# A change to a kernel

A Trainium2 kernel in Tile for eight cores. Each change is traced through the code before it is run; then its result is given, and at the end why.

## The inputs

From the reference program:

~~~python
D_MODEL = 1024
BATCH = 1
SEQ = 256
DEPTH = 1
PLE_DIM = 256
MOBA_HEADS = 8
MOBA_HEAD_DIM = 64
MOBA_BLOCK = 256
MOBA_TOPK = 3
MOBA_Q_CHUNK = 32
ROPE_THETA = 500000.0
PARTIAL_ROT = MOBA_HEAD_DIM // 4
MOBA_W = MOBA_HEADS * MOBA_HEAD_DIM
MLA_HEADS = 8
MLA_Q_LORA = 512
MLA_KV_LORA = 256
MLA_NOPE = 64
MLA_ROPE = 32
MLA_V = 64
MLA_QK = MLA_NOPE + MLA_ROPE
MLA_ROPE_THETA = 10000.0
ATTN_Q_BLOCK = 128
PEER_HEADS = 8
PEER_N_KEYS = 128
PEER_N_EXPERTS = PEER_N_KEYS * PEER_N_KEYS
PEER_KEY_DIM = 256
PEER_TOPK = 16
PEER_TOKEN_CHUNK = 128
N_BRANCH = 2
IN_SPLITS = [MOBA_W, 2 * MOBA_W, 3 * MOBA_W, 3 * MOBA_W + MLA_Q_LORA,
             3 * MOBA_W + MLA_Q_LORA + MLA_KV_LORA,
             3 * MOBA_W + MLA_Q_LORA + MLA_KV_LORA + MLA_ROPE,
             3 * MOBA_W + MLA_Q_LORA + MLA_KV_LORA + MLA_ROPE + D_MODEL]
IN_COLS = 3 * MOBA_W + MLA_Q_LORA + MLA_KV_LORA + MLA_ROPE + N_BRANCH * D_MODEL
DEEPNORM_ALPHA = (2.0 * DEPTH) ** 0.25
NEG_INF = -1e30
def setup_float32(seed: int = 0) -> dict:
    key = jax.random.key(0)
    ks = jax.random.split(key, 24)
    f32 = jnp.float32
    L, D = DEPTH, D_MODEL
    def nrm(k, shape, scale):
        return jax.random.normal(k, shape, f32) * scale
    return {
        "x": nrm(ks[0], (BATCH, SEQ, D), 1.0),
        "p": nrm(ks[1], (DEPTH, BATCH, SEQ, PLE_DIM), 1.0),
        "w_in": nrm(ks[2], (L, D, IN_COLS), D ** -0.5),
        "b_gates": nrm(ks[3], (L, N_BRANCH, D), 0.02),
        "mla_q_norm": 1.0 + nrm(ks[4], (L, MLA_Q_LORA), 0.02),
        "w_q_up": nrm(ks[5], (L, MLA_Q_LORA, MLA_HEADS * MLA_QK), MLA_Q_LORA ** -0.5),
        "mla_kv_norm": 1.0 + nrm(ks[6], (L, MLA_KV_LORA), 0.02),
        "w_kv_up": nrm(ks[7], (L, MLA_KV_LORA, MLA_HEADS * (MLA_NOPE + MLA_V)), MLA_KV_LORA ** -0.5),
        "w_branch_moba": nrm(ks[8], (L, MOBA_W, D), MOBA_W ** -0.5),
        "w_branch_mla": nrm(ks[9], (L, MLA_HEADS * MLA_V, D), (MLA_HEADS * MLA_V) ** -0.5),
        "w_out": nrm(ks[10], (L, D, D), D ** -0.5 * DEEPNORM_BETA),
        "ln1_g": 1.0 + nrm(ks[11], (L, D), 0.02),
        "ln1_b": nrm(ks[12], (L, D), 0.02),
        "peer_w_q": nrm(ks[13], (L, D, PEER_HEADS * PEER_KEY_DIM), D ** -0.5),
        "peer_sub_keys": nrm(ks[14], (L, PEER_HEADS, 2, PEER_N_KEYS, PEER_KEY_DIM // 2), (PEER_KEY_DIM // 2) ** -0.5),
        "peer_u": nrm(ks[15], (L, PEER_N_EXPERTS, D), D ** -0.5),
        "peer_v": nrm(ks[16], (L, PEER_N_EXPERTS, D), DEEPNORM_BETA),
        "w_ple_proj": nrm(ks[17], (L, PLE_DIM, D), PLE_DIM ** -0.5 * DEEPNORM_BETA),
        "w_ple_gate": nrm(ks[18], (L, D, D), D ** -0.5),
        "b_ple_gate": nrm(ks[19], (L, D), 0.02),
        "ln2_g": 1.0 + nrm(ks[20], (L, D), 0.02),
        "ln2_b": nrm(ks[21], (L, D), 0.02),
    }
def setup_float32(seed=0):
    import zlib
    import numpy as np
    out = dict(_drawn_inputs(seed))
    spreads = {}
    factors = {'b_gates': 8.0,
     'mla_q_norm': 7.383,
     'mla_kv_norm': 5.68,
     'b_ple_gate': 30.446,
     'ln2_g': 8.792,
     'ln2_b': 8.126}
    for name, (base, spread) in spreads.items():
        noise = np.random.default_rng([zlib.crc32(name.encode()), seed]).standard_normal(out[name].shape)
        drawn = base * np.exp(spread * noise) if base else spread * noise
        out[name] = __import__('jax').numpy.asarray(drawn.astype(out[name].dtype))
    for name, factor in factors.items():
        out[name] = (out[name] * factor).astype(out[name].dtype)
    return out
def setup_inputs():
    return {k: jnp.asarray(v).astype(jnp.bfloat16) for k, v in setup_float32(0).items()}
~~~

## The kernel

This version passes the check below. Parts that the changes do not touch are left out, as marked.

~~~python
import numpy as np
from concourse import mybir, bass
from concourse.kernels.custom_comms import mesh
from concourse.masks import make_identity
BF = mybir.dt.bfloat16
F32 = mybir.dt.float32
I32 = mybir.dt.int32
A = mybir.AluOpType
AF = mybir.ActivationFunctionType
AX = mybir.AxisListType
ET = mybir.EngineType
G8 = [list(range(8))]
MESH = ("core_a", "core_b", "hbm")
ALPHA = 2.0 ** 0.25
# ... lines 15 to 41 left out
def kernel(tc, ins, outs):
    nc = tc.nc
    cst_d = nc.inline_tensor(_consts(), name="cst")
    cp, sp = _rope(16, 500000.0)
    cm, sm = _rope(32, 10000.0)
    tabp_d = nc.inline_tensor(np.concatenate([cp, sp], 0), name="tabp")
    tabm_d = nc.inline_tensor(np.concatenate([cm, sm], 0), name="tabm")
    V, S, T, P = nc.vector, nc.scalar, nc.tensor, nc.gpsimd
    dma = nc.sync.dma_start
    def rows(ap, p=128):
        return ap.rearrange("(c p) n -> p c n", p=p)
    def after(inst, on):
        tc.add_manual_dep(inst.ins, on.ins.name,
                          mybir.DependencyInfo(mybir.DependencyClass.Sync, mybir.DependencyReason.DATA), reason="pace")
    def exchange(out, in_, reading=False, **word):
        with tc.collective(replica_groups=G8, shared_outs=[out], shared_ins=[in_] if reading else [], sems=1) as cc:
            (recv,) = cc.sems
            inc = cc.remote_dma_broadcast_einops(out, in_, remote_sem=recv, **word)
            trig = cc.last_trigger
            cc.wait_inc(recv, inc, acquire=[out], acquire_for_writing=[in_] if reading else [])
        return trig
# ... lines 63 to 76 stand in the diff
        for n in range(2):
            dma(out=x[:, n, :], in_=ins["x"][0, 128 * n:128 * n + 128, :])
# ... lines 79 to 97 stand in the diff
        tabp = p1.tile([128, 256], F32, name="tabp")
        P.memset(tabp[0:80, :], 0.0)
        dma(out=tabp[0:16, :], in_=tabp_d[0:16, :])
# ... lines 101 to 239 stand in the diff
                T.matmul(pqk[0:80, b, :], wqk[:, c, 80 * b:80 * b + 80], xT[:, c, :], start=c == 0, stop=c == 7)
        qk = p1.tile([64, 2, 256], BF, name="qk")
        tq = p1.tile([80, 2, 256], F32, name="tq")
# ... lines 243 to 248 stand in the diff
            T.matmul(ps[:], qT[:, 128 * n:128 * n + 128], kT[:, 0:N], start=True, stop=True)
            s = p1.tile([128, N], F32, name=f"s{nm_}{n}")
            st = p1.tile([128, 4], F32, name=f"st{nm_}{n}")
            V.tensor_tensor_reduce(s[:], ps[:], mask[n], scale, 3e38, A.add, A.min, st[:, 0:1])
            S.activation(s[:], s[:], AF.Exp, bias=st[:, 0:1], scale=-1.0, accum_out=st[:, 1:2])
            return s, st
        def flip(s, st, n, nm_):
            V.reciprocal(st[:, 2:3], st[:, 1:2])
            dg = p1.tile([128, 128], F32, name=f"dg{nm_}{n}")
            V.tensor_scalar(dg[:], idf, st[:, 2:3], None, A.mult)
            pp = mm([128, n + 1, 128])
            for k in range(n + 1):
                T.matmul(pp[:, k, :], s[:, 128 * k:128 * k + 128], dg[:], start=True, stop=True)
# ... lines 262 to 286 stand in the diff
            values(pya, 0, lambda k: va[:, k, :], pTa[n], n)
# ... lines 288 to 296 stand in the diff
                T.matmul(pg[:, b, :], wg[:, c, 128 * b:128 * b + 128], xT[:, c, :], start=c == 0, stop=c == 7)
# ... lines 298 to 333 stand in the diff
        pmx = mm([128, 256])
        for hl in range(2):
            for r in range(8):
# ... lines 337 to 408 stand in the diff
            sc2 = p2.tile([128, 4, 128], F32, name="sc2")
            tv = p2.tile([128, 4, 16], F32, name="tv")
            for k in range(4):
                V.max(tv[:, k, 0:8], scf[:, k, :])
            for k in range(4):
                V.match_replace(sc2[:, k, :], tv[:, k, 0:8], scf[:, k, :], -3e38)
            for k in range(4):
                V.max(tv[:, k, 8:16], sc2[:, k, :])
            cand = p2.tile([128, 2, NCAND], F32, name="cand")
            cand2 = p2.tile([128, 2, NCAND], F32, name="cand2")
            code = p2.tile([128, 2, NCAND], I32, name="code")
            tix = p2.tile([128, 4, 16], I32, name="tix")
            def regions(f, dst, src):
                sv = src.rearrange("p (h q) a -> p h q a", h=2)
                for (a0, na, b0, nb, o) in ((0, 2, 0, 16, 0), (2, 14, 0, 2, 32), (2, 3, 2, 3, 60)):
                    for hh in range(2):
                        f(dst[:, hh, o:o + na * nb].rearrange("p (a b) -> p a b", b=nb),
                          sv[:, hh, 0, a0:a0 + na].unsqueeze(2).to_broadcast([128, na, nb]),
                          sv[:, hh, 1, b0:b0 + nb].unsqueeze(1).to_broadcast([128, na, nb]))
            regions(lambda o, a, b: V.tensor_tensor(o, a, b, A.add), cand, tv[:])
            bv = p2.tile([128, 2, 16], F32, name="bv")
# ... lines 430 to 432 left out
            V.tensor_scalar(nb_[:], bv[:, :, 0], -1.0, None, A.mult)
            ex = p2.tile([128, 2, NCAND], F32, name="ex")
            for hh in range(2):
                S.activation(ex[:, hh, :], cand[:, hh, :], AF.Exp, bias=nb_[:, hh:hh + 1])
            S.activation(dum[:], eps[:, 0:1], AF.Gelu)
# ... lines 438 to 441 left out
            V.tensor_scalar(tix[:], tv[:].bitcast(I32), 127, None, A.bitwise_and)
            regions(lambda o, a, b: V.scalar_tensor_tensor(o, a, 128.0, b, A.mult, A.add), code, tix[:])
            for hh in range(2):
                V.scalar_tensor_tensor(ex[:, hh, :], cand[:, hh, :], bv[:, hh, 15:16], ex[:, hh, :], A.is_ge, A.mult)
            pk = p2.tile([128, 2, NCAND], I32, name="pk")
            V.scalar_tensor_tensor(pk[:], ex[:].bitcast(I32), -16384, code[:], A.bitwise_and, A.bitwise_or)
            pkf = pk[:].bitcast(F32)
            gv = p2.tile([128, 2, 16], F32, name="gv")
            for hh in range(2):
                V.max(gv[:, hh, 0:8], pkf[:, hh, :])
            for hh in range(2):
                V.match_replace(cand2[:, hh, :], gv[:, hh, 0:8], pkf[:, hh, :], -1.0)
# ... lines 454 to 471 stand in the diff
                Am = poh.tile([128, 128, 8], BF, name="Am", tag="Am")
                V.tensor_tensor(Bm[:], iota8[:], tt[:, 1, sl].unsqueeze(1).to_broadcast([128, 128, 8]), A.is_equal)
                V.tensor_tensor(Am[:], iota8[:], tt[:, 0, sl].unsqueeze(1).to_broadcast([128, 128, 8]), A.is_equal)
                V.tensor_tensor(Am[:], Am[:], tt[:, 2, sl].unsqueeze(1).to_broadcast([128, 128, 8]), A.mult)
                return Bm, Am
            gs = [p2.tile([128, 8, 16, 16], BF, name=f"gs{n}") for n in range(2)]
            gr = [p2.tile([128, 8, 16, 16], BF, name=f"gr{n}") for n in range(2)]
            W = [p2.tile([128, 16, 8, 16], BF, name=f"W{n}") for n in range(2)]
            def dense(c, oh):
                Bm, Am = oh
                for k in range(2):
                    pG = mm([128, 4, 128])
                    for b in range(4):
                        T.matmul(pG[:, b, :], Bm[:, :, 4 * k + b], Am[:, :, 4 * k + b], start=True, stop=True)
                    o = 8 * (c % 2) + 4 * k
                    S.copy(gs[c // 2][:, :, :, o:o + 4], pG[:].rearrange("p t (s i) -> p s i t", s=8))
            def send(n):
                return exchange(gr[n][:].rearrange("p r i t -> p r (i t)"), gs[n][:].rearrange("p r i t -> p r (i t)"),
                                rearrange="R P S F -> S P R F")
            def weigh(n):
# ... lines 492 to 515 stand in the diff
                after(load_v(k), t0)
            wpg = p2.tile([128, 8, 1024], BF, name="wpg")
            for k in range(2):
                after(dma(out=wpg[:, 4 * k:4 * k + 4, :], in_=rows(ins["w_ple_gate"][0, 512 * k:512 * k + 512, :])), t1)
            wpp = p2.tile([128, 2, 1024], BF, name="wpp")
# ... lines 521 to 532 stand in the diff
            for n in range(2):
                po = [mm([128, 512]) for _ in range(2)]
                for i in range(16):
                    lw = W[n][:, i].rearrange("p r t -> p (r t)")
                    for d in range(2):
                        T.matmul(po[d][:], lw, vt[:, i, 512 * d:512 * d + 512], start=i == 0, stop=i == 15)
                part = p2.tile([128, 1024], BF, name=f"part{n}")
                V.tensor_copy(part[:, 0:512], po[0][:])
                S.copy(part[:, 512:1024], po[1][:])
                mesh.tile_mesh_reducescatter_device(tc, z[64 * n:64 * n + 64, :], part[:], "R (S p) (q f) -> S (q p) f",
                                                    sizes=dict(S=8, q=4), replica_groups=G8)
            ppo = pst.tile([128, 2, 32], BF, name="ppo", tag="pt")
            for c in range(2):
                T.transpose(ppo[:, c, :], pow_[:, 128 * c:128 * c + 128], idb[0:32, 0:32])
            poT = p2.tile([128, 2, 32], BF, name="poT")
            V.tensor_copy(poT[:], ppo[:])
            ppp = mm([128, 256])
            for c in range(2):
                for q in range(4):
                    T.matmul(ppp[32 * q:32 * q + 32, :], poT[:, c, :], wpp[:, c, 256 * q:256 * q + 256], start=c == 0, stop=c == 1)
            pph = p2.tile([128, 256], F32, name="pph")
            S.mul(pph[:], ppp[:], 0.5)
            pgt = mm([128, 256])
            T.matmul(pgt[:], sel_b[:], lnr[:, 4, :], start=True, stop=False)
            pz = mm([128, 256])
            T.matmul(pz[:], perm[:], z[:], start=True, stop=True)
            r = p2.tile([128, 256], F32, name="r")
            V.scalar_tensor_tensor(r[:], h[:], ALPHA, pz[:], A.mult, A.add)
            prT = mm([128, 2, 128])
            for j in range(2):
                T.transpose(prT[:, j, :], r[:, 128 * j:128 * j + 128], idf)
            rT = p2.tile([128, 2, 128], BF, name="rT")
            V.tensor_copy(rT[:], prT[:])
            for m in range(8):
                for q in range(4):
                    T.matmul(pgt[32 * q:32 * q + 32, :], rT[:, m % 2, 32 * (m // 2):32 * (m // 2) + 32],
# ... lines 569 to 575 stand in the diff
            V.scalar_tensor_tensor(r2[:], gz[:], 1.0, r[:], A.mult, A.add, accum_out=l2[:, 0:1])
            ob = p2.tile([128, 256], BF, name="ob")
            layer_norm(ob[:], r2, l2, 2, "2", p2)
            oall = p2.tile([128, 8, 256], BF, name="oall")
            exchange(oall[:], ob[:], repeat="R p f -> S p R f")
            ov = outs[0][0].rearrange("(r t) (q f) -> q t r f", r=8, q=4)
            for q in range(4):
                dma(out=ov[q], in_=oall[32 * q:32 * q + 32])
~~~

## The check

Each version is built for the chip and then run in the instruction-level simulator with its race detector on. The run must end, and the outputs must be finite and agree with the reference within bounds. A version can fail by a data race, a semaphore race, a deadlock, NaN or inf, wrong values, a read of memory that it has not written, or a refusal by the build. The simulator fills memory that was never written with NaN and refuses most reads of bytes that still belong to an earlier tile. Tile gives a tile its slot at its first write; tiles of one tag take their slots in the order in which the code first writes them, while other ready work may be reordered; a deadlock over slots is found when the kernel is built.

## Change 1, to the kernel above

~~~diff
--- before.py
+++ after.py
@@ -63,14 +63,12 @@
     with (
         tc.manual_schedule(engines={ET.PE, ET.DVE, ET.Activation, ET.SP}),
         tc.sbuf_pool(name="p0", bufs=1) as p0,
-        tc.sbuf_pool(name="un", bufs=4) as pun,
+        tc.sbuf_pool(name="un", bufs=6) as pun,
         tc.psum_pool(name="pst", bufs=2) as pst,
         tc.psum_pool(name="psm", bufs=6) as psm,
     ):
         def mm(shape):
             return psm.tile(shape, F32, name="mm", tag="mm")
-        r1p = tc.sbuf_pool(name="r1", bufs=1)
-        r1 = r1p.__enter__()
         p1p = tc.sbuf_pool(name="p1", bufs=1)
         p1 = p1p.__enter__()
         x = p1.tile([128, 2, 1024], BF, name="x")
@@ -79,19 +77,17 @@
         win = ins["w_in"]
         wk = p1.tile([128, 8, 320], BF, name="wk")
         dma(out=wk[:, :, 0:288], in_=rows(win[0, :, 2048:2336]))
-        wkv_b = p1.tile([128, 2, 128], BF, name="wkv_b")
-        dma(out=wkv_b[:], in_=rows(ins["w_kv_up"][0]))
+        pid = nc.sync.partition_id()
+        xs = p1.tile([32, 1024], BF, name="xs")
+        dma(out=xs[:], in_=ins["x"][0, bass.ds(pid * 32, 32), :])
+        tabo = p1.tile([128, 32], F32, name="tabo")
+        dma(out=tabo[64:128, :], in_=tabm_d[:, bass.ds(pid * 32, 32)])
         gn_b = p1.tile([128, 6], BF, name="gn_b")
         dma(out=gn_b[:, 0:4], in_=ins["mla_q_norm"][0].rearrange("(c p) -> p c", p=128))
         dma(out=gn_b[:, 4:6], in_=ins["mla_kv_norm"][0].rearrange("(c p) -> p c", p=128))
         wc = p1.tile([128, 8, 512], BF, name="wc")
         for k in range(2):
             dma(out=wc[:, :, 256 * k:256 * k + 256], in_=rows(win[0, :, 1536 + 256 * k:1792 + 256 * k]))
-        pid = nc.sync.partition_id()
-        wqu_b = p1.tile([128, 4, 96], BF, name="wqu_b")
-        dma(out=wqu_b[:], in_=rows(ins["w_q_up"][0]))
-        tabm = p1.tile([128, 256], F32, name="tabm")
-        dma(out=tabm[64:128, :], in_=tabm_d[:])
         wqk = p1.tile([128, 8, 160], BF, name="wqk")
         dma(out=wqk[:, :, 0:64], in_=rows(win[0, :, bass.ds(pid * 64, 64)]))
         dma(out=wqk[:, :, 80:144], in_=rows(win[0, :, bass.ds(pid * 64 + 512, 64)]))
@@ -101,139 +97,109 @@
         dma(out=tabp[64:80, :], in_=tabp_d[16:32, :])
         wv = p1.tile([128, 8, 64], BF, name="wv")
         dma(out=wv[:], in_=rows(win[0, :, bass.ds(pid * 64 + 1024, 64)]))
+        wkv = p1.tile([128, 2, 128], BF, name="wkv")
+        dma(out=wkv[:], in_=rows(ins["w_kv_up"][0]))
+        wqu = p1.tile([128, 4, 128], BF, name="wqu")
+        dma(out=wqu[:, :, 0:96], in_=rows(ins["w_q_up"][0]))
+        tabm = p1.tile([128, 256], F32, name="tabm")
+        dma(out=tabm[64:128, :], in_=tabm_d[:])
+        idb = p0.tile([128, 128], BF, name="idb")
+        make_identity(nc, idb[:])
+        ones = p0.tile([128, 2, 128], BF, name="ones")
+        P.memset(ones[:, 0], 1.0 / 512)
+        P.memset(ones[:, 1], 1.0 / 256)
+        eps = p0.tile([128, 2], F32, name="eps")
+        P.memset(eps[:, 0:1], 1e-6)
+        P.memset(eps[:, 1:2], 1e-5)
+        dum = p0.tile([128, 1], F32, name="dum")
+        pay = p1.tile([128, 448], BF, name="pay")
+        P.memset(pay[:, 384:448], 0.0)
+        P.memset(tabm[0:64, :], 1.0)
+        gn = p1.tile([128, 6], F32, name="gn")
+        P.tensor_copy(gn[:], gn_b[:])
+        P.tensor_scalar_mul(wk[:, :, 288:304], wk[:, :, 272:288], -1.0)
+        P.tensor_copy(wk[:, :, 304:320], wk[:, :, 256:272])
+        idf_t = p0.tile([128, 128], F32, name="idf")
+        make_identity(nc, idf_t[:])
+        idf = idf_t[:]
+        mask1 = p1.tile([128, 256], F32, name="mask1")
+        P.memset(mask1[:], 0.0)
+        P.affine_select(out=mask1[:, 128:256], in_=mask1[:, 128:256], compare_op=A.is_ge, fill=-1e30, base=0,
+                        pattern=[[-1, 128]], channel_multiplier=1)
+        mask = [mask1[:, 128:256], mask1[:]]
+        for o in (0, 80):
+            P.tensor_scalar_mul(wqk[:, :, o + 64:o + 72], wqk[:, :, o + 8:o + 16], -1.0)
+            P.tensor_copy(wqk[:, :, o + 72:o + 80], wqk[:, :, o:o + 8])
+        P.tensor_scalar_mul(wqu[:, :, 96:112], wqu[:, :, 80:96], -1.0)
+        P.tensor_copy(wqu[:, :, 112:128], wqu[:, :, 64:80])
+        S.activation(dum[:], eps[:, 0:1], AF.Sqrt)
+        xT = p1.tile([128, 8, 256], BF, name="xT")
+        xTo = p1.tile([128, 8, 32], BF, name="xTo")
+        for n in range(2):
+            pt = pst.tile([128, 8, 128], BF, name="pt", tag="pt")
+            for c in range(8):
+                T.transpose(pt[:, c, :], x[:, n, 128 * c:128 * c + 128], idb[:])
+            V.tensor_copy(xT[:, 0:4, 128 * n:128 * n + 128], pt[:, 0:4])
+            S.copy(xT[:, 4:8, 128 * n:128 * n + 128], pt[:, 4:8])
+        pt = pst.tile([128, 8, 32], BF, name="pto", tag="pt")
+        for c in range(8):
+            T.transpose(pt[:, c, :], xs[:, 128 * c:128 * c + 128], idb[0:32, 0:32])
+        V.tensor_copy(xTo[:], pt[:])
+        pck = mm([128, 3, 32])
+        for m in range(2):
+            for c in range(8):
+                T.matmul(pck[:, m, :], wk[:, c, 128 * m:128 * m + 128], xTo[:, c, :], start=c == 0, stop=c == 7)
+        for c in range(8):
+            T.matmul(pck[64:128, 2, :], wk[:, c, 256:320], xTo[:, c, :], start=c == 0, stop=c == 7)
+        pcq = mm([128, 4, 32])
+        for m in range(4):
+            for c in range(8):
+                T.matmul(pcq[:, m, :], wc[:, c, 128 * m:128 * m + 128], xTo[:, c, :], start=c == 0, stop=c == 7)
+        cg = p1.tile([128, 6, 32], F32, name="cg")
+        sq = p1.tile([128, 6, 32], BF, name="sq")
+        rs = p1.tile([128, 2, 32], F32, name="rs")
+        hi = pay[:, 0:192].rearrange("p (m t) -> p m t", t=32)
+        lo = pay[:, 192:384].rearrange("p (m t) -> p m t", t=32)
+        kr = p1.tile([128, 32], F32, name="kr")
+        V.tensor_tensor(kr[64:128], pck[64:128, 2, :], tabo[64:128], A.mult)
+        V.tensor_tensor(pay[64:96, 384:448].bitcast(F32), kr[64:96], kr[96:128], A.add)
+        for k, pc, m0, nm in ((1, pck, 4, 2), (0, pcq, 0, 4)):
+            S.activation(sq[:, m0:m0 + nm], pc[:, 0:nm], AF.Square)
+            V.tensor_tensor(cg[:, m0:m0 + nm], pc[:, 0:nm], gn[:, m0:m0 + nm].unsqueeze(2).to_broadcast([128, nm, 32]), A.mult)
+            ps = mm([128, 32])
+            for c in range(nm):
+                T.matmul(ps[:], ones[:, k], sq[:, m0 + c], start=c == 0, stop=c == nm - 1)
+            S.activation(rs[:, k], ps[:], AF.Sqrt, bias=eps[:, 0:1])
+            V.reciprocal(rs[:, k], rs[:, k])
+            V.tensor_tensor(cg[:, m0:m0 + nm], cg[:, m0:m0 + nm], rs[:, k].unsqueeze(1).to_broadcast([128, nm, 32]), A.mult)
+            V.tensor_copy(hi[:, m0:m0 + nm], cg[:, m0:m0 + nm])
+            V.tensor_tensor(lo[:, m0:m0 + nm], cg[:, m0:m0 + nm], hi[:, m0:m0 + nm], A.subtract)
+        S.activation(dum[:], eps[:, 0:1], AF.Exp)
+        call = p1.tile([128, 8, 448], BF, name="call")
+        tC = exchange(call[:], pay[:], repeat="R p f -> S p R f")
         wg = p1.tile([128, 8, 256], BF, name="wg")
-        dma(out=wg[:, :, 0:128], in_=rows(win[0, :, bass.ds(pid * 128 + 2336, 128)]))
+        after(dma(out=wg[:, :, 0:128], in_=rows(win[0, :, bass.ds(pid * 128 + 2336, 128)])), tC)
         dma(out=wg[:, :, 128:256], in_=rows(win[0, :, bass.ds(pid * 128 + 3360, 128)]))
         bg_b = p1.tile([128, 2], BF, name="bg_b")
         dma(out=bg_b[:], in_=ins["b_gates"][0].rearrange("b p -> p b"))
         wb = p1.tile([128, 8, 128], BF, name="wb")
         dma(out=wb[0:64], in_=rows(ins["w_branch_moba"][0], 64))
         dma(out=wb[64:128], in_=rows(ins["w_branch_mla"][0], 64))
-        xo_b = p1.tile([128, 256], BF, name="xo_b")
-        for q in range(4):
-            dma(out=xo_b[32 * q:32 * q + 32, :], in_=ins["x"][0, bass.ds(pid * 32, 32), 256 * q:256 * q + 256])
-        lnr = p0.tile([4, 5, 256], BF, name="lnr")
-        for k, nm in enumerate(["ln1_g", "ln1_b", "ln2_g", "ln2_b", "b_ple_gate"]):
-            dma(out=lnr[:, k, :], in_=ins[nm][0].rearrange("(q f) -> q f", q=4))
-        cst = p0.tile([128, 384], F32, name="cst")
-        dma(out=cst[:], in_=cst_d[:])
-        keys_n = p1.tile([128, 16, 128], BF, name="keys_n")
-        dma(out=keys_n[:], in_=ins["peer_sub_keys"][0].rearrange("h p n d -> n (h p) d"))
         wo = p1.tile([128, 8, 1024], BF, name="wo")
+        def load_wo(k):
+            return dma(out=wo[:, 2 * k:2 * k + 2, :], in_=rows(ins["w_out"][0, 256 * k:256 * k + 256, :]))
         for k in range(2):
-            dma(out=wo[:, 4 * k:4 * k + 4, :], in_=rows(ins["w_out"][0, 512 * k:512 * k + 512, :]))
-        wq = r1.tile([128, 8, 2048], BF, name="wq")
-        def load_wq(k):
-            return dma(out=wq[:, 2 * k:2 * k + 2, :], in_=rows(ins["peer_w_q"][0, 256 * k:256 * k + 256, :]))
+            load_wo(k)
         un = {}
         def load_u(k):
             un[k] = pun.tile([128, 2, 1024], BF, name="un", tag="un")
             return dma(out=un[k][:], in_=rows(ins["peer_u"][0, 256 * k:256 * k + 256, :]))
-        idb = p0.tile([128, 128], BF, name="idb")
-        make_identity(nc, idb[:])
-        ones = p0.tile([128, 2], BF, name="ones")
-        P.memset(ones[:, 0:1], 1.0 / 512)
-        P.memset(ones[:, 1:2], 1.0 / 256)
-        eps = p0.tile([128, 2], F32, name="eps")
-        P.memset(eps[:, 0:1], 1e-6)
-        P.memset(eps[:, 1:2], 1e-5)
-        idf_t = p0.tile([128, 128], F32, name="idf")
-        make_identity(nc, idf_t[:])
-        idf = idf_t[:]
-        P.memset(tabm[0:64, :], 1.0)
-        mask1 = p1.tile([128, 256], F32, name="mask1")
-        P.memset(mask1[:], 0.0)
-        P.affine_select(out=mask1[:, 128:256], in_=mask1[:, 128:256], compare_op=A.is_ge, fill=-1e30, base=0,
-                        pattern=[[-1, 128]], channel_multiplier=1)
-        mask = [mask1[:, 128:256], mask1[:]]
-        gn = p1.tile([128, 6], F32, name="gn")
-        P.tensor_copy(gn[:], gn_b[:])
-        P.tensor_scalar_mul(wk[:, :, 288:304], wk[:, :, 272:288], -1.0)
-        P.tensor_copy(wk[:, :, 304:320], wk[:, :, 256:272])
-        wkv = p1.tile([128, 2, 128], F32, name="wkv")
-        for c in range(2):
-            P.tensor_scalar(wkv[:, c, :], wkv_b[:, c, :], gn[:, 4 + c:5 + c], None, A.mult)
-        wqu = p1.tile([128, 4, 128], F32, name="wqu")
-        for c in range(4):
-            P.tensor_scalar(wqu[:, c, 0:96], wqu_b[:, c, :], gn[:, c:c + 1], None, A.mult)
-        P.tensor_scalar_mul(wqu[:, :, 96:112], wqu[:, :, 80:96], -1.0)
-        P.tensor_copy(wqu[:, :, 112:128], wqu[:, :, 64:80])
-        for o in (0, 80):
-            P.tensor_scalar_mul(wqk[:, :, o + 64:o + 72], wqk[:, :, o + 8:o + 16], -1.0)
-            P.tensor_copy(wqk[:, :, o + 72:o + 80], wqk[:, :, o:o + 8])
         bgh = p1.tile([128, 2], F32, name="bgh")
         P.tensor_scalar_mul(bgh[:], bg_b[:], 0.5)
         iota7 = p0.tile([128, 4, 128], I32, name="iota7")
         P.iota(iota7[:], pattern=[[0, 4], [1, 128]], base=0, channel_multiplier=0)
         iota8 = p0.tile([128, 128, 8], BF, name="iota8")
         P.iota(iota8[:], pattern=[[1, 128], [0, 8]], base=0, channel_multiplier=0, allow_small_or_imprecise_dtypes=True)
-        blk = cst[:, 0:128]
-        sel_b = p0.tile([4, 128], BF, name="sel_b")
-        P.tensor_copy(sel_b[:], cst[0:4, 128:256])
-        perm = p0.tile([128, 128], BF, name="perm")
-        P.tensor_copy(perm[:], cst[:, 256:384])
-        xo = p0.tile([128, 256], F32, name="xo")
-        P.tensor_scalar_mul(xo[:], xo_b[:], ALPHA)
-        dum = p0.tile([128, 1], F32, name="dum")
-        S.activation(dum[:], eps[:, 0:1], AF.Sqrt)
-        xT = p1.tile([128, 8, 256], BF, name="xT")
-        for n in range(2):
-            pt = pst.tile([128, 8, 128], BF, name="pt", tag="pt")
-            for c in range(8):
-                T.transpose(pt[:, c, :], x[:, n, 128 * c:128 * c + 128], idb[:])
-            V.tensor_copy(xT[:, 0:4, 128 * n:128 * n + 128], pt[:, 0:4])
-            S.copy(xT[:, 4:8, 128 * n:128 * n + 128], pt[:, 4:8])
-        cs = p1.tile([128, 6, 256], F32, name="cs")
-        sq = p1.tile([128, 6, 256], BF, name="sq")
-        def latent(d, w, o):
-            pc = mm([128, 2, 256])
-            for b in range(2):
-                for c in range(8):
-                    T.matmul(pc[:, b, :], w[:, c, o + 128 * b:o + 128 * b + 128], xT[:, c, :], start=c == 0, stop=c == 7)
-            S.activation(sq[:, 2 * d:2 * d + 2, :], pc[:], AF.Square)
-            V.tensor_copy(cs[:, 2 * d:2 * d + 2, :], pc[:])
-        latent(2, wk, 0)
-        pkr = mm([128, 256])
-        for c in range(8):
-            T.matmul(pkr[64:128, :], wk[:, c, 256:320], xT[:, c, :], start=c == 0, stop=c == 7)
-        km = p1.tile([128, 256], F32, name="km")
-        V.tensor_tensor(km[64:128], pkr[64:128], tabm[64:128], A.mult)
-        V.tensor_tensor(km[64:96], km[64:96], km[96:128], A.add)
-        psk = mm([128, 2])
-        for n in range(2):
-            for c in range(2):
-                T.matmul(psk[:, n:n + 1], sq[:, 4 + c, 128 * n:128 * n + 128], ones[:, 1:2], start=c == 0, stop=c == 1)
-        rk = p1.tile([128, 2], F32, name="rk")
-        S.activation(rk[:], psk[:], AF.Sqrt, bias=eps[:, 0:1])
-        V.reciprocal(rk[:], rk[:])
-        latent(0, wc, 0)
-        pkv = mm([128, 2, 128])
-        for n in range(2):
-            for c in range(2):
-                T.matmul(pkv[:, n, :], cs[:, 4 + c, 128 * n:128 * n + 128], wkv[:, c, :], start=c == 0, stop=c == 1)
-        kvs = p1.tile([128, 2, 128], F32, name="kvs")
-        for n in range(2):
-            V.tensor_scalar(kvs[:, n, :], pkv[:, n, :], rk[:, n:n + 1], None, A.mult)
-        latent(1, wc, 256)
-        pkT = mm([128, 2, 128])
-        for n in range(2):
-            T.transpose(pkT[0:64, n, :], kvs[:, n, 0:64], idf)
-        S.copy(km[0:64], pkT[0:64].rearrange("p a b -> p (a b)"))
-        psq = mm([128, 2])
-        for n in range(2):
-            for c in range(4):
-                T.matmul(psq[:, n:n + 1], sq[:, c, 128 * n:128 * n + 128], ones[:, 0:1], start=c == 0, stop=c == 3)
-        pqm = mm([128, 256])
-        for c in range(4):
-            T.matmul(pqm[:], wqu[:, c, :], cs[:, c, :], start=c == 0, stop=c == 3)
-        nq = p1.tile([128, 2], F32, name="nq")
-        S.activation(nq[:], psq[:], AF.Sqrt, bias=eps[:, 0:1])
-        S.activation(dum[:], eps[:, 0:1], AF.Exp)
-        V.reciprocal(nq[:], nq[:])
-        V.tensor_scalar(nq[:], nq[:], -(96.0 ** -0.5), None, A.mult)
-        qm = p1.tile([128, 256], F32, name="qm")
-        V.tensor_tensor(qm[:], pqm[:], tabm[:], A.mult)
-        V.tensor_tensor(qm[64:96], qm[64:96], qm[96:128], A.add)
         pqk = mm([128, 2, 256])
         for b in range(2):
             for c in range(8):
@@ -243,6 +209,12 @@
         S.copy(qk[:], pqk[0:64])
         V.tensor_tensor(tq[:], pqk[0:80], tabp[0:80].unsqueeze(1).to_broadcast([80, 2, 256]), A.mult)
         V.tensor_tensor(qk[0:16], tq[0:16], tq[64:80], A.add)
+        pv = mm([128, 2, 64])
+        for n in range(2):
+            for c in range(8):
+                T.matmul(pv[:, n, :], xT[:, c, 128 * n:128 * n + 128], wv[:, c, :], start=c == 0, stop=c == 7)
+        va = p1.tile([128, 2, 64], F32, name="va")
+        S.copy(va[:], pv[:])
         def score(qT, kT, n, scale, nm_):
             N = 128 * (n + 1)
             ps = mm([128, N])
@@ -262,25 +234,10 @@
             pT = p1.tile([128, n + 1, 128], F32, name=f"pT{nm_}{n}")
             (S.copy if n else V.tensor_copy)(pT[:], pp[:])
             return pT
-        def values(py, lo, vt_, pT, n):
+        def values(py, lo_, vt_, pT, n):
             for k in range(n + 1):
-                T.matmul(py[lo:lo + 64, 128 * n:128 * n + 128], vt_(k), pT[:, k, :], start=k == 0, stop=k == n)
-        aB = [score(qm[0:96, :], km[0:96, :], n, nq[:, n:n + 1], "b") for n in range(2)]
-        pv = mm([128, 2, 64])
-        for n in range(2):
-            for c in range(8):
-                T.matmul(pv[:, n, :], xT[:, c, 128 * n:128 * n + 128], wv[:, c, :], start=c == 0, stop=c == 7)
-        va = p1.tile([128, 2, 64], F32, name="va")
+                T.matmul(py[lo_:lo_ + 64, 128 * n:128 * n + 128], vt_(k), pT[:, k, :], start=k == 0, stop=k == n)
         aA = [score(qk[:, 0, :], qk[:, 1, :], n, -(64.0 ** -0.5), "a") for n in range(2)]
-        S.copy(va[:], pv[:])
-        pTb = [flip(*aB[n], n, "b") for n in range(2)]
-        pyb = mm([128, 256])
-        for n in range(2):
-            values(pyb, 64, lambda k: kvs[:, k, 64:128], pTb[n], n)
-        ysb = p1.tile([128, 256], BF, name="ysb")
-        S.copy(ysb[64:128, :], pyb[64:128, :])
-        yallb = p1.tile([128, 8, 256], BF, name="yallb")
-        exchange(yallb[64:128], ysb[64:128, :], repeat="R p f -> S p R f")
         pTa = [flip(*aA[n], n, "a") for n in range(2)]
         pya = mm([128, 256])
         for n in range(2):
@@ -288,9 +245,60 @@
         ysa = p1.tile([128, 256], BF, name="ysa")
         V.tensor_copy(ysa[0:64, :], pya[0:64, :])
         yalla = p1.tile([128, 8, 256], BF, name="yalla")
-        tY = exchange(yalla[0:64], ysa[0:64, :], repeat="R p f -> S p R f")
-        for k in range(1):
-            after(load_wq(k), tY)
+        tYa = exchange(yalla[0:64], ysa[0:64, :], repeat="R p f -> S p R f")
+        after(load_wo(2), tYa)
+        load_wo(3)
+        def lat(h_, m):
+            return call[:, :, 192 * h_ + 32 * m:192 * h_ + 32 * m + 32]
+        pkv = mm([128, 256])
+        for c in range(4):
+            T.matmul(pkv[:], wkv[:, c % 2, :], lat(c // 2, 4 + c % 2), start=c == 0, stop=c == 3)
+        km = p1.tile([128, 256], F32, name="km")
+        S.copy(km[64:96].rearrange("p (r t) -> p r t", r=8), call[64:96, :, 384:448].bitcast(F32))
+        S.copy(km[0:64], pkv[0:64])
+        vT = p1.tile([128, 256], F32, name="vT")
+        V.tensor_copy(vT[64:128], pkv[64:128])
+        pqm = mm([128, 256])
+        for c in range(8):
+            T.matmul(pqm[:], wqu[:, c % 4, :], lat(c // 4, c % 4), start=c == 0, stop=c == 7)
+        qm = p1.tile([128, 256], F32, name="qm")
+        V.tensor_tensor(qm[:], pqm[:], tabm[:], A.mult)
+        V.tensor_tensor(qm[64:96], qm[64:96], qm[96:128], A.add)
+        aB = [score(qm[0:96, :], km[0:96, :], n, -(96.0 ** -0.5), "b") for n in range(2)]
+        pvt = mm([128, 2, 64])
+        for n in range(2):
+            T.transpose(pvt[:, n, :], vT[64:128, 128 * n:128 * n + 128], idf[64:128, 64:128])
+        vm = p1.tile([128, 2, 64], F32, name="vm")
+        S.copy(vm[:], pvt[:])
+        pTb = [flip(*aB[n], n, "b") for n in range(2)]
+        pyb = mm([128, 256])
+        for n in range(2):
+            values(pyb, 64, lambda k: vm[:, k, :], pTb[n], n)
+        ysb = p1.tile([128, 256], BF, name="ysb")
+        V.tensor_copy(ysb[64:128, :], pyb[64:128, :])
+        yallb = p1.tile([128, 8, 256], BF, name="yallb")
+        tYb = exchange(yallb[64:128], ysb[64:128, :], repeat="R p f -> S p R f")
+        lnr = p0.tile([4, 5, 256], BF, name="lnr")
+        for k, nm in enumerate(["ln1_g", "ln1_b", "ln2_g", "ln2_b", "b_ple_gate"]):
+            d = dma(out=lnr[:, k, :], in_=ins[nm][0].rearrange("(q f) -> q f", q=4))
+            if k == 0:
+                after(d, tYb)
+        cst = p0.tile([128, 384], F32, name="cst")
+        dma(out=cst[:], in_=cst_d[:])
+        xo_b = p1.tile([128, 256], BF, name="xo_b")
+        for q in range(4):
+            dma(out=xo_b[32 * q:32 * q + 32, :], in_=ins["x"][0, bass.ds(pid * 32, 32), 256 * q:256 * q + 256])
+        keys_n = p1.tile([128, 2, 128], BF, name="keys_n")
+        dma(out=keys_n[:], in_=ins["peer_sub_keys"][0, bass.ds(pid, 1)].rearrange("h p n d -> n (h p) d"))
+        wq = p1.tile([128, 8, 256], BF, name="wq")
+        dma(out=wq[:], in_=rows(ins["peer_w_q"][0, :, bass.ds(pid * 256, 256)]))
+        blk = cst[:, 0:128]
+        sel_b = p0.tile([4, 128], BF, name="sel_b")
+        P.tensor_copy(sel_b[:], cst[0:4, 128:256])
+        perm = p0.tile([128, 128], BF, name="perm")
+        P.tensor_copy(perm[:], cst[:, 256:384])
+        xo = p0.tile([128, 256], F32, name="xo")
+        P.tensor_scalar_mul(xo[:], xo_b[:], ALPHA)
         pg = mm([128, 2, 256])
         for b in range(2):
             for c in range(8):
@@ -298,36 +306,41 @@
         th = p1.tile([128, 2, 256], F32, name="th")
         for b in range(2):
             S.activation(th[:, b, :], pg[:, b, :], AF.Tanh, bias=bgh[:, b:b + 1], scale=0.5)
+        S.activation(dum[:], eps[:, 0:1], AF.Sqrt)
+        uT = p0.tile([128, 16, 8, 128], BF, name="uT")
+        def turn(i, cp):
+            pt = pst.tile([128, 8, 128], BF, name="pt", tag="pt")
+            for c in range(8):
+                T.transpose(pt[:, c, :], un[i // 2][:, i % 2, 128 * c:128 * c + 128], idb[:])
+            cp(uT[:, i], pt[:])
+        m1 = p1.tile([128, 256], F32, name="m1")
+        m2 = p1.tile([128, 256], F32, name="m2")
+        pA = mm([128, 256])
+        for r in range(8):
+            T.matmul(pA[:], wb[0:64, r, :], yalla[0:64, r, :], start=r == 0, stop=r == 7)
+        V.scalar_tensor_tensor(m1[:], th[:, 0, :], 1.0, pA[:], A.add, A.mult)
+        pB = mm([128, 256])
+        for r in range(8):
+            T.matmul(pB[:], wb[64:128, r, :], yallb[64:128, r, :], start=r == 0, stop=r == 7)
+        V.scalar_tensor_tensor(m2[:], th[:, 1, :], 1.0, pB[:], A.add, A.mult)
+        mgs = p1.tile([128, 8, 32], F32, name="mgs")
+        V.tensor_tensor(mgs[:].rearrange("p s t -> p (s t)"), m1[:], m2[:], A.add)
+        mgf = p1.tile([128, 8, 32], F32, name="mgf")
+        tM = exchange(mgf[:], mgs[:], rearrange="R P S F -> S P R F")
+        for k in range(5):
+            d = load_u(k)
+            if k == 0:
+                after(d, tM)
         lnv = p0.tile([128, 4, 256], F32, name="lnv")
         for k in range(2):
             pl = mm([128, 2, 256])
             T.matmul(pl[:], sel_b[:], lnr[:, 2 * k:2 * k + 2, :], start=True, stop=True)
             S.copy(lnv[:, 2 * k:2 * k + 2, :], pl[:])
-        keysT = p0.tile([128, 16, 128], F32, name="keysT")
-        for k in range(2):
-            pt = pst.tile([128, 8, 128], BF, name="pt", tag="pt")
-            for c in range(8):
-                T.transpose(pt[:, c, :], keys_n[:, 8 * k + c, :], idb[:])
-            V.tensor_copy(keysT[:, 8 * k:8 * k + 8, :], pt[:])
-        m1 = p1.tile([128, 256], F32, name="m1")
-        m2 = p1.tile([128, 256], F32, name="m2")
-        pB = mm([128, 256])
-        for r in range(8):
-            T.matmul(pB[:], wb[64:128, r, :], yallb[64:128, r, :], start=r == 0, stop=r == 7)
-        V.scalar_tensor_tensor(m2[:], th[:, 1, :], 1.0, pB[:], A.add, A.mult)
-        pA = mm([128, 256])
-        for r in range(8):
-            T.matmul(pA[:], wb[0:64, r, :], yalla[0:64, r, :], start=r == 0, stop=r == 7)
-        V.scalar_tensor_tensor(m1[:], th[:, 0, :], 1.0, pA[:], A.add, A.mult)
-        mgs = p1.tile([128, 8, 32], F32, name="mgs")
-        V.tensor_tensor(mgs[:].rearrange("p s t -> p (s t)"), m1[:], m2[:], A.add)
-        mgf = p1.tile([128, 8, 32], F32, name="mgf")
-        tM = exchange(mgf[:], mgs[:], rearrange="R P S F -> S P R F")
-        for k in range(1, 4):
-            after(load_wq(k), tM)
-        for k in range(2):
-            after(load_u(k), tM)
-        S.activation(dum[:], eps[:, 0:1], AF.Ln)
+        keysT = p0.tile([128, 2, 128], F32, name="keysT")
+        pt = pst.tile([128, 2, 128], BF, name="ptk", tag="pt")
+        for c in range(2):
+            T.transpose(pt[:, c, :], keys_n[:, c, :], idb[:])
+        S.copy(keysT[:], pt[:])
         mgr = p1.tile([128, 2, 8, 32], BF, name="mgr")
         V.tensor_copy(mgr[:, 0], mgf[:])
         V.tensor_tensor(mgr[:, 1], mgf[:], mgr[:, 0], A.subtract)
@@ -337,72 +350,78 @@
                 for q in range(4):
                     T.matmul(pmx[32 * q:32 * q + 32, :], mgr[:, hl, r, :], wo[:, r, 256 * q:256 * q + 256],
                              start=r == 0 and hl == 0, stop=r == 7 and hl == 1)
-        def layer_norm(out, a, st, gi, nm_, pool):
+        def layer_norm(out, a, st, gi, nm_, pool, between=None):
             junk = pool.tile([128, 256], F32, name="junk" + nm_)
-            S.activation(junk[:], a[:], AF.Square, accum_out=st[:, 1:2])
+            V.scalar_tensor_tensor(junk[:], a[:], 1.0, a[:], A.mult, A.mult, accum_out=st[:, 1:2])
             pl = mm([128, 2])
             T.matmul(pl[:], blk, st[:, 0:2], start=True, stop=True)
             V.tensor_copy(st[:, 2:4], pl[:])
             V.scalar_tensor_tensor(st[:, 4:5], st[:, 2:3], st[:, 2:3], st[:, 3:4], A.mult, A.subtract)
-            S.activation(st[:, 5:6], st[:, 4:5], AF.Ln, bias=eps[:, 1:2], scale=-1.0)
-            S.activation(st[:, 6:7], st[:, 5:6], AF.Exp, scale=-0.5)
+            S.activation(st[:, 5:6], st[:, 4:5], AF.Sqrt, bias=eps[:, 1:2], scale=-1.0)
             V.scalar_tensor_tensor(junk[:], a[:], st[:, 2:3], lnv[:, gi, :], A.subtract, A.mult)
+            V.reciprocal(st[:, 6:7], st[:, 5:6])
             V.scalar_tensor_tensor(out, junk[:], st[:, 6:7], lnv[:, gi + 1, :], A.mult, A.add)
         rr = p1.tile([128, 256], F32, name="rr")
         l1 = p1.tile([128, 8], F32, name="l1")
         V.scalar_tensor_tensor(rr[:], pmx[:], 0.5, xo[:], A.mult, A.add, accum_out=l1[:, 0:1])
         h = p0.tile([128, 256], F32, name="h")
         layer_norm(h[:], rr, l1, 0, "1", p1)
+        S.activation(dum[:], eps[:, 0:1], AF.Exp)
         phT = mm([128, 2, 128])
         for j in range(2):
             T.transpose(phT[:, j, :], h[:, 128 * j:128 * j + 128], idf)
         hT = p0.tile([128, 2, 2, 128], BF, name="hT")
         V.tensor_copy(hT[:, 0], phT[:])
-        hall = p0.tile([128, 8, 2, 128], BF, name="hall")
-        tH = exchange(hall[:].rearrange("p r j t -> p r (j t)"), hT[:, 0].rearrange("p j t -> p (j t)"),
-                      repeat="R p f -> S p R f")
+        hall = [p0.tile([128, 8, 2, 128], BF, name=f"hall{k}") for k in range(2)]
+        def share(k):
+            return exchange(hall[k][:].rearrange("p r j t -> p r (j t)"), hT[:, k].rearrange("p j t -> p (j t)"),
+                            repeat="R p f -> S p R f")
+        share(0)
         V.tensor_tensor(hT[:, 1], phT[:], hT[:, 0], A.subtract)
-        for k in range(2, 8):
-            after(load_u(k), tH)
-        qs = p0.tile([128, 16, 32], F32, name="qs")
-        for g in range(4):
-            pq = mm([128, 4, 64])
-            for m4 in range(4):
-                hp = 4 * g + m4
+        tH = share(1)
+        for k in range(5, 8):
+            d = load_u(k)
+            if k == 5:
+                after(d, tH)
+        turn(0, S.copy)
+        turn(1, S.copy)
+        turn(2, V.tensor_copy)
+        turn(3, S.copy)
+        def tokens(k, m):
+            return hall[k][:, :, m % 2, 32 * (m // 2):32 * (m // 2) + 32]
+        pq = [mm([128, 256]) for _ in range(2)]
+        for k in range(2):
+            for b in range(2):
                 for m in range(8):
-                    T.matmul(pq[:, m4, :], wq[:, m, 128 * hp:128 * hp + 128],
-                             hT[:, :, m % 2, 32 * (m // 2):32 * (m // 2) + 32], start=m == 0, stop=m == 7)
-            V.tensor_reduce(qs[:, 4 * g:4 * g + 4, :], pq[:].rearrange("p m (l t) -> p m t l", l=2), AX.X, A.add)
+                    T.matmul(pq[b][:], wq[:, m, 128 * b:128 * b + 128], tokens(k, m),
+                             start=k == 0 and m == 0, stop=k == 1 and m == 7)
+        qs = p0.tile([128, 2, 2, 8, 16], F32, name="qs")
+        for b in range(2):
+            (V.tensor_copy if b else S.copy)(qs[:, b].rearrange("p n r t -> p r n t"),
+                                             pq[b][:].rearrange("p (r n t) -> p r n t", r=8, n=2))
         psc = mm([128, 4, 128])
-        for hp4 in range(4):
-            for g in range(4):
-                T.matmul(psc[32 * g:32 * g + 32, hp4, :], qs[:, 4 * g + hp4, :], keysT[:, 4 * g + hp4, :], start=True, stop=True)
+        for b in range(2):
+            for n in range(2):
+                T.matmul(psc[:, 2 * n + b, :], qs[:, b, n].rearrange("p r t -> p (r t)"), keysT[:, b, :], start=True, stop=True)
         p1p.__exit__(None, None, None)
-        r1p.__exit__(None, None, None)
         with (
-            tc.sbuf_pool(name="r1b", bufs=1, reuse_waits="tile") as r1b,
             tc.sbuf_pool(name="p2", bufs=1, reuse_waits="tile") as p2,
             tc.sbuf_pool(name="oh", bufs=2, reuse_waits="tile") as poh,
         ):
-            vt = r1b.tile([128, 16, 1024], BF, name="vt")
+            vt = p2.tile([128, 16, 1024], BF, name="vt")
             def load_v(k):
                 return dma(out=vt[:, 4 * k:4 * k + 4, :], in_=rows(ins["peer_v"][0, 512 * k:512 * k + 512, :]))
             for k in range(2):
-                after(load_v(k), tH)
-            uT = p2.tile([128, 16, 8, 128], BF, name="uT")
+                load_v(k)
             ge = p2.tile([128, 16, 8, 2, 16], BF, name="ge")
-            def turn(i, cp):
-                pt = pst.tile([128, 8, 128], BF, name="pt", tag="pt")
-                for c in range(8):
-                    T.transpose(pt[:, c, :], un[i // 2][:, i % 2, 128 * c:128 * c + 128], idb[:])
-                cp(uT[:, i], pt[:])
             def experts(i2):
                 pa = mm([128, 2, 256])
                 for b in range(2):
                     for m in range(8):
-                        T.matmul(pa[:, b, :], uT[:, 2 * i2 + b, m, :],
-                                 hall[:, :, m % 2, 32 * (m // 2):32 * (m // 2) + 32], start=m == 0, stop=m == 7)
+                        T.matmul(pa[:, b, :], uT[:, 2 * i2 + b, m, :], tokens(0, m), start=m == 0, stop=m == 7)
                 S.activation(ge[:, 2 * i2:2 * i2 + 2].rearrange("p i r n t -> p i (r n t)"), pa[:], AF.Gelu)
+            for i in range(4, 8):
+                turn(i, S.copy)
             sc = p2.tile([128, 4, 128], I32, name="sc")
             V.scalar_tensor_tensor(sc[:], psc[:].bitcast(I32), -128, iota7[:], A.bitwise_and, A.bitwise_or)
             scf = sc[:].bitcast(F32)
@@ -454,18 +473,28 @@
             for hh in range(2):
                 V.max(gv[:, hh, 8:16], cand2[:, hh, :])
             gi = gv[:].bitcast(I32)
-            ij = p2.tile([128, 3, 2, 16], I32, name="ij")
-            V.tensor_scalar(ij[:, 2], gi, -16384, None, A.bitwise_and)
-            V.tensor_scalar(ij[:, 1], gi, 127, None, A.bitwise_and)
-            V.tensor_scalar(ij[:, 0], gi, 7, 127, A.logical_shift_right, A.bitwise_and)
+            ij = p2.tile([128, 2, 16], I32, name="ij")
+            V.tensor_scalar(ij[:], gi, 16383, None, A.bitwise_and)
             bs = p2.tile([128, 2], F32, name="bs")
-            V.tensor_reduce(bs[:], ij[:, 2].bitcast(F32), AX.X, A.add)
-            tsrc = p2.tile([128, 3, 2, 16], BF, name="tsrc")
-            V.tensor_copy(tsrc[:, 0:2], ij[:, 0:2])
+            V.tensor_reduce(bs[:], gv[:], AX.X, A.add)
             V.reciprocal(bs[:], bs[:])
-            V.tensor_tensor(tsrc[:, 2], ij[:, 2].bitcast(F32), bs[:].unsqueeze(2).to_broadcast([128, 2, 16]), A.mult)
+            V.tensor_tensor(gv[:], gv[:], bs[:].unsqueeze(2).to_broadcast([128, 2, 16]), A.mult)
+            pick = p2.tile([128, 2, 16], I32, name="pick")
+            V.scalar_tensor_tensor(pick[:], gi, -16384, ij[:], A.bitwise_and, A.bitwise_or)
+            mine = p2.tile([128, 2, 8, 16], F32, name="mine")
+            exchange(mine[0:16], pick[:].bitcast(F32), rearrange="R (S p) n k -> S p n R k", sizes=dict(S=8))
+            ptt = mm([128, 2, 16])
+            pti = ptt[:].bitcast(I32).rearrange("p n t -> p (n t)")
             tt = p2.tile([128, 3, 32], BF, name="tt")
-            V.transpose(tt[:].rearrange("p a b -> p (a b)"), tsrc[:].rearrange("p a h k -> p (a h k)"))
+            tti = p2.tile([128, 3, 32], I32, name="tti")
+            def unpack():
+                for n in range(2):
+                    T.transpose(ptt[:, n, :], mine[0:16, n].rearrange("p r k -> p (r k)"), idf[0:16, 0:16])
+                V.tensor_scalar(tti[:, 1], pti, 127, None, A.bitwise_and)
+                V.tensor_scalar(tti[:, 0], pti, 7, 127, A.logical_shift_right, A.bitwise_and)
+                V.tensor_scalar(tti[:, 2], pti, -16384, None, A.bitwise_and)
+                V.tensor_copy(tt[:, 0:2], tti[:, 0:2])
+                V.tensor_copy(tt[:, 2], tti[:, 2].bitcast(F32))
             def onehots(c):
                 sl = slice(8 * c, 8 * c + 8)
                 Bm = poh.tile([128, 128, 8], BF, name="Bm", tag="Bm")
@@ -492,24 +521,28 @@
                 for i in range(0, 16, 4):
                     V.tensor_tensor(W[n][:, i:i + 4], ge[:, i:i + 4, :, n, :],
                                     gr[n][:, :, i:i + 4, :].rearrange("p r i t -> p i r t"), A.mult)
+            for i in range(8, 10):
+                turn(i, S.copy)
             for i2 in range(4):
-                for b in range(2):
-                    turn(2 * i2 + b, S.copy)
-                if i2 > 0:
-                    experts(i2 - 1)
+                experts(i2)
+            for i in range(10, 12):
+                turn(i, S.copy)
+            unpack()
             oh0 = onehots(0)
             oh1 = onehots(1)
+            experts(4)
+            for i in range(12, 14):
+                turn(i, S.copy)
             dense(0, oh0)
-            experts(3)
+            experts(5)
             dense(1, oh1)
             t0 = send(0)
             oh2 = onehots(2)
             oh3 = onehots(3)
-            for i2 in range(4, 6):
-                for b in range(2):
-                    turn(2 * i2 + b, S.copy)
+            for i in range(14, 16):
+                turn(i, S.copy)
             dense(2, oh2)
-            experts(4)
+            experts(6)
             dense(3, oh3)
             t1 = send(1)
             for k in range(2, 4):
@@ -521,12 +554,7 @@
             after(dma(out=wpp[:], in_=rows(ins["w_ple_proj"][0])), t1)
             pow_ = p2.tile([32, 256], BF, name="pow_")
             after(dma(out=pow_[:], in_=ins["p"][0, 0]), t1)
-            experts(5)
-            for i2 in range(6, 8):
-                for b in range(2):
-                    turn(2 * i2 + b, V.tensor_copy if b else S.copy)
-            for i2 in range(6, 8):
-                experts(i2)
+            experts(7)
             weigh(0)
             weigh(1)
             z = p2.tile([128, 256], BF, name="z")
@@ -569,7 +597,7 @@
                              wpg[:, m, 256 * q:256 * q + 256], start=False, stop=m == 7)
             gz = p2.tile([128, 256], F32, name="gz")
             S.activation(gz[:], pgt[:], AF.Tanh, scale=0.5)
-            S.activation(dum[:], eps[:, 0:1], AF.Ln)
+            S.activation(dum[:], eps[:, 0:1], AF.Sqrt)
             V.scalar_tensor_tensor(gz[:], gz[:], 1.0, pph[:], A.add, A.mult)
             l2 = p2.tile([128, 8], F32, name="l2")
             r2 = p2.tile([128, 256], F32, name="r2")
~~~

### Trace

1. Hunks in order.
 - Pools: `un` 4 to 6 slots, `r1` gone.
 - Loads: `xs`, `tabo`, raw `wkv` and `wqu`; `ones` becomes [128,2,128]; new `pay`.
 - Latents for this core's 32 tokens: `pck`, `pcq`, `cg`, `sq`, `rs`, hi/lo in `pay`, exchanged into `call`.
 - Branch a before branch b; `pkv`, `km`, `vT`, `pqm`, `pvt`, `vm` rebuilt from `call`.
 - Late loads: `lnr`, `cst`, `keys_n` [128,2,128], `wq` [128,8,256] for one head.
 - `uT` moves to p0; turns 0 to 3 come early; layer norm uses Sqrt and reciprocal.
 - Two `hall` exchanges, `pq`, `qs`, `psc` per head; `vt` moves to p2, and its pacing on `tH` goes.
 - `pick` exchanged into `mine`; `unpack` fills `tt`; experts and turns interleave anew.

2. Latent inputs. `xs` holds rows 32·pid to 32·pid+31; eight transposes with `idb[0:32, 0:32]` give pt [128,8,32], copied whole to `xTo`. `pck` is 3·32·4 = 384 bytes, one bank. Groups m=0, m=1 and the 64:128 group run one after another, each complete (c=7) before the next start. Does a later start spoil an earlier sum? It clears bits, not data, per the Trainium skill's PSUM page, and the earlier group adds nothing more. `pck[0:64, 2]` is never written, and the reads are `pc[:, 0:nm]` with nm=2 and `pck[64:128, 2, :]`, so nothing unwritten is read.

3. Norm loop. Trip one: k=1, m0=4, nm=2; `ones[:, 1]` is 1/256, so `ps` holds the mean square on every partition. Trip two: k=0, m0=0, nm=4, 1/512. `gn[:, 0:4]` is the q norm and 4:6 the kv norm, which matches m0. The squares come from raw `pc`, before the gain. The old code put `gn` into the weights; raw `wkv` and `wqu` are now right because `cg` carries it.

4. Is all of `pay` written before it is sent? Columns 0:192 (hi, m 0..5), 192:384 (lo) and 384:448 (memset, then `kr` sums on 64:96). 192+192+64 = 448, complete. The float view starts at byte 768, a multiple of 4; rows of `call` are 896 bytes apart, also a multiple of 4. `kr[64:96]` and `kr[96:128]` start in different quadrants; the VectorE page allows a hang from such an operation only with a later exposed one, and Tile inserts that wait. The removed `km` add had the same form.
 One doubt remains: the `kr` words travel as bf16 halves, and a low half may look like a bf16 NaN. The transfer is bf16 to bf16, a byte copy, and the only reader views them as F32: `call[64:96, :, 384:448].bitcast(F32)`. No arithmetic sees the halves.

5. Using `call`. `lat(h_, m)` takes columns 192h+32m to +32 for 8 ranks: 256 tokens in order. `pkv`: c=0,1 use hi m=4,5; c=2,3 use lo m=4,5. `pqm`: c=0..3 hi, c=4..7 lo. `wqu[:, :, 96:128]` is filled from 64:96 before use. `km` 0:64 and 64:96 are both written before `score` reads `km[0:96]`. `vT[64:128]` is transposed with `idf[64:128, 64:128]`, a true identity on the same partitions; the output is [128,64] per n. Softmax scale 96^-0.5 replaces `nq`, since q is already normalised.

6. SP order. `wg` waits for tC, whose inputs (`wk`, `wc`, `gn_b`, `xs`, `tabo`) all precede it. `load_wo(2)` waits for tYa, needing `wqk`, `tabp`, `wv`: earlier. `lnr` waits for tYb, needing `wkv`, `wqu`, `tabm`: earlier. `load_u(0)` waits for tM, needing `wg`, `wb`, `bg_b`: earlier. `load_u(5)` waits for tH, needing `lnr`, `cst`, `xo_b`, all of `wo`: earlier. `wq` and `keys_n` also precede. No cycle.

7. Slots of `un`. Loads 0 to 5 take six slots. `load_u(6)` needs un[0] free: turns 0 and 1. `load_u(7)` needs un[1]: turns 2 and 3. Could SP block those turns? They read only un[0] and un[1], loaded earlier on SP; their `pst` slots are freed by ACT or DVE copies that await no later load. Turns 12,13 read un[6] and 14,15 un[7], after those releases. Experts: 4 after 8,9; 5 after 10,11; 6 after 12,13; 7 after 14,15. Every `uT` row is written before its matmul.

8. Head split. hall column r,j,32q+t is feature 256q+128j+p = 128m+p for m=2q+j, matching `wq[:, m]`. `pq[0]` and `pq[1]` are separate tiles, so the interleaving of k and b over open groups does not share a bank. `qs` reorders (r n t) to (n r t); `psc[:, 2n+b]` has partitions 16r+t. `regions` splits (h q) with h=n, q=b, consistent.

9. `pick`. `ij` is taken from `gi` before `gv` is scaled in place, then the scaled high bits join it; the overlap is one tile and is ordered by access tracking. The sum now includes the 14 code bits, at most 2^-9 relative: too small to matter against bf16 weights.

10. Exchange into `mine`. Source partition 16S+p goes to core S, partition p; with R the head, mine[0:16, n, R, k] has 2·8·16 values, all sent. Each `ptt[:, n, :]` is [128,16] from [16,128] with `idf[0:16, 0:16]`; tokens land at 16n+t, and partitions are (head, k), the contraction `dense` wants. Float weights are normal positive numbers, so code bits survive an exact transpose. Is `sizes` accepted through `**word`? The printed lines do not show that signature; the reduce-scatter call takes a keyword of that name.

11. PSUM `mm`, six slots. `ptt` is created before experts 0 to 3 but first written in `unpack`, after them. ACT's earlier Exp waits only on DVE work fed by `psc`; then turn copies and Gelus drain the `pa` tiles. DVE's `tti` waits on the transposes, which wait on the exchange fed by earlier DVE work. No circle closes.

12. p0 is about 60 KiB with 32 KiB `uT` and 8 KiB `hall`; `un` is 24 KiB; p1 is roughly 101 KiB, p2 roughly 109 KiB, with 8 KiB of `oh` beside it. About 200 of 208 KiB, so it fits. `load_v` lost its pacing, so can it overwrite live p1 bytes? p2 has `reuse_waits="tile"`, so each overlapped tile is waited for; `hall`, `uT` and `qs` sit in p0.

13. Layer norm: st4 is mean² − E[x²]; Sqrt with scale −1 and bias 1e-5 gives the deviation, and the reciprocal is read after it is written. `accum_out` with a multiply as second operation must sum; the Trainium skill does not say which operation folds this form, and printed uses have add.

14. Weighing: no definite fault. The riskiest new access is `load_u(6)` into un[0]'s slot, closed by turns 0 and 1 standing on PE ahead of anything that needs that load; next comes the 16-partition `mine` exchange, whose index map closes in step 10. Residual doubt lies in `sizes`, `accum_out` and the bf16 carriage of floats. The forecast is a pass.

Verdict before the run: it passes the check (chance of passing: 75 in 100).

### Result

The version produced NaN or inf.

~~~text
concourse.bass_interp.WorkerFailure: Worker process crashed during simulation: 2 (exit code 1), 3 (exit code 1), 6 (exit code 1), 8 (exit code 1)
Worker 2 raised bass_rust.NonfiniteError: pay_155 has 2 nan elements, 0.003487723214285714%
(The other workers' errors are in this exception's `raised`, and on stderr.)
~~~

## Trying a fix

Worker 2 found 2 nan elements in `pay_155`. The tile has 128·448 = 57344 bf16 elements, and 2 of those are the printed 0.0034877 percent, so `pay` was counted as bf16. Columns 0:384 hold bf16 results and 384:448 start as zeros, but the change stores the float32 sum of `kr` over 64:96 through `.bitcast(F32)`. That leaves 32·32 words; a low half with exponent bits all ones and a nonzero fraction is a bf16 NaN, and `exchange(call[:], pay[:], ...)` reads it as one. Step 4 raised this and dismissed it. The rotary key can travel as finite bf16 numbers: a high part and a remainder, as `hi` and `lo` do, added on arrival. That mends it however the tile is viewed. `pick` is already sent as F32 into the F32 tile `mine`.

~~~diff
--- before.py
+++ after.py
@@ -163,5 +163,7 @@
         kr = p1.tile([128, 32], F32, name="kr")
         V.tensor_tensor(kr[64:128], pck[64:128, 2, :], tabo[64:128], A.mult)
-        V.tensor_tensor(pay[64:96, 384:448].bitcast(F32), kr[64:96], kr[96:128], A.add)
+        V.tensor_tensor(kr[64:96], kr[64:96], kr[96:128], A.add)
+        V.tensor_copy(pay[64:96, 384:416], kr[64:96])
+        V.tensor_tensor(pay[64:96, 416:448], kr[64:96], pay[64:96, 384:416], A.subtract)
         for k, pc, m0, nm in ((1, pck, 4, 2), (0, pcq, 0, 4)):
             S.activation(sq[:, m0:m0 + nm], pc[:, 0:nm], AF.Square)
@@ -255,5 +257,5 @@
             T.matmul(pkv[:], wkv[:, c % 2, :], lat(c // 2, 4 + c % 2), start=c == 0, stop=c == 3)
         km = p1.tile([128, 256], F32, name="km")
-        S.copy(km[64:96].rearrange("p (r t) -> p r t", r=8), call[64:96, :, 384:448].bitcast(F32))
+        V.tensor_tensor(km[64:96].rearrange("p (r t) -> p r t", r=8), call[64:96, :, 384:416], call[64:96, :, 416:448], A.add)
         S.copy(km[0:64], pkv[0:64])
         vT = p1.tile([128, 256], F32, name="vT")
~~~

Every element of `pay` is now a finite bf16 value, and 32 + 32 columns fill 384:448 exactly, with no new tile or space. The rotary key keeps about 16 bits, as the latents do, which should fit the bounds. The later DVE add waits for the same exchange as `vT`, so no circle arises. The remaining risk is a fault hidden until now: `accum_out` folded with a multiply, the `sizes` keyword, or the new exchanges. Chance of passing: 77 in 100.

The patched version passed the check.

The run confirms that a finite bf16 pair in columns 384:448 clears the failure; the version was not run on a chip. The message names the tile and no instruction, so that `exchange` is the objecting read is an inference. The patch removes the NaN patterns that the check counts, but it mends no fault that a chip would meet, since the unpatched bytes would arrive and be read back as the same F32 words. The price is the exact fp32 rotary key, and the `km` copy on ScalarE becomes an add on VectorE. Exchanging both tiles under F32 views is another place to mend.

## Why change 1 failed

The check lists NaN or inf as a failure of its own, and the message counts bf16 elements. Before the change the rotary sum was written and read in the F32 tile `km` on its own core and was not sent.

On a chip only the checker objects: source and destination share one dtype, so the copy casts nothing, and `km` takes the words back as F32.

The trace in hindsight. Step 4 went wrong. It named the exact hazard and closed it with "the only reader views them as F32" and "No arithmetic sees the halves." The first holds only for the words after they arrive: `exchange(call[:], pay[:], ...)` takes all 448 columns as BF before `km` reads anything. The second answers a question about the chip, not about the check.

It assumed that a byte copy is not inspected. The declaration `BF`, the `.bitcast(F32)` on the write and the un-bitcast `pay[:]` in the exchange showed the mismatch. If the low bits are roughly random, 1,024 low halves per core at about 1 in 256 make NaN patterns very probable on eight cores.

Step 14 ranked this last, as "bf16 carriage of floats". Step 10 asked whether bits survive for `pick`, which is sent under an F32 view; step 4 never compared the two. The patched version passes with `mine`, `sizes` and the `accum_out` of the layer norm unchanged, so the other doubts of step 14 did not fail the check.

To carry over. When a change packs fp32 words into a bf16 tile that is then sent under its bf16 dtype, count the low halves that could be NaN patterns: this checker counted such a tile as bf16. Splitting each word into a bf16 high part and a bf16 remainder, added on arrival, keeps every element finite at the price of some low bits.
